# A change to a kernel

A Trainium2 kernel in raw Bass. Each change is traced through the code before it is run; then its result is given, and at the end why.

## The inputs

From the reference program:

~~~python
D_MODEL = 1024
BATCH = 1
SEQ = 256
DEPTH = 1
DEC_BATCH = 8
DEC_SEQ = 16
PAST_LEN = 512
CHUNK = 64
DK_A = 128
DV_A = 128
H_A = (D_MODEL // 2) // DV_A
QK_A = H_A * DK_A
V_A = H_A * DV_A
QKV_A = 2 * QK_A + V_A
CONV_W = 4
N_B = 64
H_B = (D_MODEL // 2) // N_B
D_B = H_B * N_B
W_LORA = 64
A_LORA = 64
G_LORA = 128
SHIFT_W = 3 * D_B + W_LORA + A_LORA + G_LORA
OFF_ALPHA = QKV_A
OFF_BETA = OFF_ALPHA + H_A
OFF_Z = OFF_BETA + H_A
OFF_RWKV = OFF_Z + V_A
OFF_MERGE = OFF_RWKV + SHIFT_W
IN_W = OFF_MERGE + 2 * D_MODEL
N_EXPERTS = 64
TOP_K = 8
N_GROUPS = 8
TOPK_GROUPS = 4
D_EXPERT = 256
D_SHARED = 256
ROUTED_SCALE = 2.5
DN_ALPHA = (2 * DEPTH) ** 0.25
DN_BETA = (8 * DEPTH) ** -0.25
LN_EPS = 1e-5
GN_EPS = 64e-5
RMS_EPS = 1e-6
kernel_name = 'hybrid_gdn_rwkv7_moe_stream_step'
~~~

The reference program's inputs, by name, type and shape:

~~~text
x_prompt: float32 [1, 256, 1024]
x_sample: float32 [8, 16, 1024]
c_prompt: float32 [1, 1024]
c_sample: float32 [8, 1024]
state_gdn_conv: float32 [1, 8, 3, 1536]
state_gdn: float32 [1, 8, 4, 128, 128]
state_rwkv_shift: float32 [1, 8, 1, 1792]
state_rwkv: float32 [1, 8, 8, 64, 64]
w_ada: float32 [1, 1024, 6144]
b_ada: float32 [1, 6144]
w_in: float32 [1, 1024, 5896]
conv_w: float32 [1, 4, 1536]
a_log: float32 [1, 4]
dt_bias: float32 [1, 4]
gdn_norm_w: float32 [1, 128]
mu_shift: float32 [1, 1792]
w0: float32 [1, 512]
w2: float32 [1, 64, 512]
a0: float32 [1, 512]
a2: float32 [1, 64, 512]
g2: float32 [1, 128, 512]
k_k: float32 [1, 512]
k_a: float32 [1, 512]
r_k: float32 [1, 8, 64]
lnx_g: float32 [1, 512]
lnx_b: float32 [1, 512]
p_a: float32 [1, 512, 1024]
p_b: float32 [1, 512, 1024]
w_o: float32 [1, 1024, 1024]
ln1_g: float32 [1, 1024]
ln1_b: float32 [1, 1024]
router_w: float32 [1, 1024, 64]
router_bias: float32 [1, 64]
we_gate: float32 [1, 64, 1024, 256]
we_up: float32 [1, 64, 1024, 256]
we_down: float32 [1, 64, 256, 1024]
ws_gate: float32 [1, 1024, 256]
ws_up: float32 [1, 1024, 256]
ws_down: float32 [1, 256, 1024]
ln2_g: float32 [1, 1024]
ln2_b: float32 [1, 1024]
~~~

## The kernel

This version passes the check below. Parts that the changes do not touch are left out, as marked.

~~~python
import concourse.bass as bass
from concourse import mybir
from contextlib import ExitStack
F32 = mybir.dt.float32
I32 = mybir.dt.int32
ALU = mybir.AluOpType
ACT = mybir.ActivationFunctionType
AX = mybir.AxisListType
P = 128
D = 1024
KC = D // P
SEQ = 256
NSEQ, LS = 8, 16
TILES = 3
T = TILES * P
HA = 4
HB, NB = 8, 64
# ... lines 18 to 20 left out
QB = QKV // P
SHIFT_W = 3 * DB + 64 + 64 + 128
RB = SHIFT_W // P
OFF_ALPHA = QKV
OFF_Z = QKV + 2 * HA
OFF_RWKV = OFF_Z + HA * P
OFF_MERGE = OFF_RWKV + SHIFT_W
# ... lines 28 to 33 left out
QW = 3 + SEQ + NSEQ * (LS + 3)
RW = 1 + SEQ + NSEQ * (LS + 1)
# ... lines 36 to 38 left out
RING = 3
# ... lines 40 to 44 left out
def hybrid_kernel(nc, x_prompt, x_sample, c_prompt, c_sample, state_gdn_conv, state_gdn,
# ... lines 46 to 51 left out
    with ctx:
# ... lines 53 to 55 left out
        def S(name):
            if name not in sems:
                sems[name] = ctx.enter_context(nc.semaphore(name))
            return sems[name]
# ... lines 60 to 68 left out
        def flat(t, n, off=0):
            names = "abcd"[:len(t.shape) - 1]
            ap = t[tuple([slice(None)] * len(t.shape))]
            if len(names) > 1:
                ap = ap.rearrange(f"p {' '.join(names)} -> p ({' '.join(names)})")
            return ap[:, off:off + n]
        ident = sb("ident", [P, P])
# ... lines 76 to 83 left out
        req_rows = sb("req_rows", [9, 2, P])
# ... lines 85 to 90 left out
        hT = sb("hT", [P, KC, T])
        cT = sb("cT", [P, KC, 9])
        modT = sb("modT", [P, 48, 9])
        qkv = sb("qkv", [P, QB, QW])
        rwp = sb("rwp", [P, RB, RW])
        zs = sb("zs", [P, TILES, DB])
        gate = sb("gate", [P, TILES, DB])
        ring = sb("ring", [P, RING, KC, 512])
# ... lines 99 to 111 left out
        NT = sb("NT", [P, 512])
        aT = sb("aT", [P, 512])
        MT = sb("MT", [P, HB, 512])
        inv = sb("inv", [P, 4, 3, 512])
        X, XT, T1, NL = inv[:, 0], inv[:, 1], inv[:, 2], inv[:, 3]
        xs = sb("xs", [P, TILES, D])
        states = sb("states", [P, 1024])
        Sg = states[:, 0:512]
# ... lines 120 to 128 left out
        h_rows = nc.dram_tensor("h_rows", [T, D], F32).ap()
        y_rows = nc.dram_tensor("y_rows", [T * N_ACT, D], F32).ap()
        c_sb = flat(gate, D)[0:9, :]
        mod_part = flat(MT, RING * 512, 1024)[0:105, :].rearrange("p (u n) -> p u n", u=RING)
# ... lines 133 to 148 left out
        DT = flat(xs, 512)
        Vt, R, vn, Kd, Ot = [flat(xs, 512, 512 * i) for i in range(1, 6)]
        gb = Ot
        vt, F3t, F4t, Zp, W1n, sp = [flat(xs, 512, 512 * i) for i in range(6)]
        Ss = flat(ring, 4096).rearrange("p (s h v) -> p s h v", s=NSEQ, h=HA)
        Zs = flat(ring, 4096, 4096).rearrange("p (s b v) -> p s b v", s=NSEQ, b=PAIRS)
        Zraw = flat(ring, 4096, 8192).rearrange("p (s b v) -> p s b v", s=NSEQ, b=PAIRS)
        sm = flat(ring, 4096, 8192).rearrange("p (a w s c) -> p a w s c", a=2, w=2, s=NSEQ)
        zout = flat(MT, 512)
        head_rows = NT[0:8, :]
        len_rows = flat(MT, T, 1792 + T)[0:8, :]
# ... lines 160 to 171 stand in the diff
        wd_ring = flat(inv, 6144).rearrange("p (a k n) -> p a k n", a=3, k=2)
        h2_tok = flat(MT, 3 * D).rearrange("p (t n) -> p t n", t=3)
        xt = flat(MT, 2 * D).rearrange("p (a n) -> p a n", a=2)
        hgT = flat(MT, 2 * D, 2 * D).rearrange("p (a k c) -> p a k c", a=2, k=KC)
        obuf = [flat(zs, D), flat(gate, D)]
        sil = flat(zs, 2 * DE, D).rearrange("p (a n) -> p a n", a=2)
        act_t = flat(gate, 2 * DE, D).rearrange("p (a n) -> p a n", a=2)
        actT = flat(rwp, 2 * DE, 4672).rearrange("p (a n) -> p a n", a=2)
        onehot = flat(qkv, 2 * TILES * P, 4096).rearrange("p (a t c) -> p a t c", a=2, t=TILES)
# ... lines 181 to 186 left out
        chosen = flat(aT, TILES * NE).rearrange("p (t e) -> p t e", t=TILES)
        y_sh = flat(F13, 3 * D).rearrange("p (t n) -> p t n", t=TILES)
        y_in = flat(ring, 3 * 4096).rearrange("p (a j n) -> p a j n", a=3, j=4)
# ... lines 190 to 195 stand in the diff
            return (6 if h % 2 == 0 else 2) + j
        def seqs(ap, n=LS):
            return ap.rearrange("p (s t) -> p s t", s=NSEQ)
        def tok(t):
            return slice(t * P, (t + 1) * P)
        def col(c):
            return par[:, c:c + 1]
        w_in_v = w_in[0].rearrange("(k p) n -> p k n", p=P)
        w_ada_v = w_ada[0].rearrange("(k p) n -> p k n", p=P)
# ... lines 205 to 213 stand in the diff
            for u in range(ROUND):
                task(0, u)
            with eng.Fori(1, full) as i:
# ... lines 217 to 226 left out
        def done(pre, name, k=0):
            shared = {"gu": 32, "wd": 16}.get(name, 0) if k == 0 else 0
# ... lines 229 to 238 left out
        def _(pool):
# ... lines 240 to 248 left out
            fill(ident[:, :], 0.0)
            where(ident[:, :], [[-1, P]], 0, 1, ALU.not_equal, 1.0)
            fill(flat(MT, RING * 512, 1024), 0.0)
# ... lines 252 to 299 left out
            pool.wait_ge(S("proj_mm"), NP_MG)
            pool.wait_ge(S("ab_mm"), 1)
            st.do(pool.memset(flat(ring, 4096, 8192), 0.0), "zraw_clear")
            for q in range(3):
                for l in range(LEVELS[q]):
                    for g in range(3):
# ... lines 306 to 308 left out
                        if l == 0 and g > 0:
                            pool.wait_ge(S("rw_mat"), HB * q + 4 * g)
# ... lines 311 to 314 left out
                        src = NT[:, :] if g == 0 else MT[:, 4 * (g - 1):4 * g, 0:P]
                        if g == 0:
                            src = src.rearrange("p (h i) -> p h i", h=4)
# ... lines 318 to 361 left out
        def _(sp_):
            def load(dst, src, name):
                sp_.dma_start(dst, src).then_inc(S(name), 16)
# ... lines 365 to 372 left out
            for b in range(QB):
                load(past_q[24 * (b % 4):24 * (b % 4 + 1), b // 4, :],
                     state_gdn_conv[0, :, :, tok(b)].rearrange("s w c -> (s w) c"), "past_in")
            with sp_.Fori(1, N_ADA // RING) as i:
                for u in range(RING):
                    sp_.wait_ge(S("ada_mm"), (i - 1) * RING + u + 1)
                    sp_.dma_start(ring[:, u], w_ada_v[:, :, bass.ds(i * (512 * RING) + 512 * u, 512)]
                                  ).then_inc(S(f"ring{u}"), 16)
            for j, (c0, w) in enumerate(RING_IN):
                n = N_ADA + j
                if j < RING:
                    sp_.wait_ge(S("ada_mm"), n - RING + 1)
                else:
                    sp_.wait_ge(S("proj_mm"), [4, 8, 12, 14, 17][j - RING])
                load(ring[:, n % RING, :, 0:w], w_in_v[:, :, c0:c0 + w], f"ring{n % RING}")
            sp_.wait_ge(S("proj_mm"), NP_MG)
            load(Ss, state_gdn[0].rearrange("s h k v -> k s h v"), "gdn_in")
            sp_.wait_ge(S("zraw_clear"), 1)
            for h in range(2):
                for s in range(NSEQ):
                    load(Zraw[64 * h:64 * h + 64, s, :, 64 * h:64 * h + 64],
                         state_rwkv[0, s, h:HB:2].rearrange("b v k -> v b k"), "rwkv_in")
# ... lines 395 to 406 left out
            n_out = 16 * (24 + 28)
            sp_.wait_ge(S("out"), n_out)
            sp_.wait_ge(S("seq_ev"), HA)
            sp_.dma_start(gdn_s[0].rearrange("s h k v -> k s h v"), Ss).then_inc(S("out"), 16)
            sp_.wait_ge(S("z_ev"), 16)
            for h in range(2):
                for s in range(NSEQ):
                    sp_.dma_start(rwkv_s[0, s, h:HB:2].rearrange("b v k -> v b k"),
# ... lines 415 to 455 stand in the diff
            def routed(pre, n_task):
                def task(i, u):
                    n = i * ROUND + u if isinstance(i, int) else None
# ... lines 459 to 464 stand in the diff
                        sp_.wait_ge(S("r_gu_mm"), NE)
                    sp_.dma_start(ring[:, slot, :, 0:DE], dyn(we_gate, e)).then_inc(S(f"r_gu{slot}"), 16)
                    sp_.dma_start(ring[:, slot, :, DE:2 * DE], dyn(we_up, e)).then_inc(S(f"r_gu{slot}"), 16)
                    if n is None or n >= 3:
                        sp_.wait_ge(S("r_dn_mm"), i * ROUND + u - 2 + done(pre, "dn_mm"))
                    elif pre == "a" and n == 2:
                        sp_.wait_ge(S("sdn_mm"), 3)
                    elif pre == "b":
# ... lines 473 to 483 left out
            for j in range(2 * TILES):
                if j >= 3:
                    sp_.wait_ge(S("y_used"), j - 2)
                load(y_in[:, j % 3], y_v[j // 2][:, 4 * (j % 2):4 * (j % 2) + 4, :], f"ring{j % 3}")
            for t in range(TILES):
                sp_.wait_ge(S("y_ready"), t + 1)
                dst = y_p[0, tok(t), :] if t < 2 else y_s.rearrange("s t d -> (s t) d")
                sp_.dma_start(dst, xs[:, t, :]).then_inc(S("out"), 16)
            sp_.wait_ge(S("out"), n_out + 48)
        @block.scalar
        def _(act):
            st = Steps(act, "act_chain")
            def load(dst, src, name):
                act.dma_start(dst, src).then_inc(S(name), 16)
            def f(out, in_, func, name=None, hold=True, **kw):
                st.do(act.activation(out, in_, func, **kw), name, hold)
# ... lines 500 to 507 left out
            load(par_a[C_ADA:C_ADA + 48, :], b_ada[0].rearrange("(b c) -> b c", c=P), "par_in")
            load(par_a[C_CONV:C_CONV + 48, :], conv_w[0].rearrange("w (b c) -> (w b) c", c=P), "par_in")
            load(par_a[C_MU:C_MU + RB, :], mu_shift[0].rearrange("(b c) -> b c", c=P), "par_in")
            for i, v in enumerate((w0[0], a0[0], k_k[0], k_a[0], r_k[0].rearrange("h n -> (h n)"))):
                load(par_b[4 * i:4 * i + 4, :], v.rearrange("(b c) -> b c", c=P), "par_in")
            load(a_neg[:, :], a_log[0].partition_broadcast(P), "row_in")
            load(dtb[:, :], dt_bias[0].partition_broadcast(P), "row_in")
            load(gnw[:, :], gdn_norm_w[0].partition_broadcast(P), "row_in")
            load(lnx[:, 0, :], lnx_g[0].partition_broadcast(P), "row_in")
            load(lnx[:, 1, :], lnx_b[0].partition_broadcast(P), "row_in")
            act.wait_ge(S("pool_chain"), n_ident[0])
            for n in range(N_ADA):
                act.wait_ge(S("ada_mm"), n + 1)
                if n >= RING:
                    act.wait_ge(S("ada_t"), n - RING + 1)
                for j in range(4):
                    rows = slice(32 * j, 32 * j + 9)
                    f(mod_part[rows, n % RING, :], bank[[3, 4, 6][n % RING]][rows, :], ACT.Copy,
                      "ada_row" if j == 3 else "act_chain", hold=False)
            load(w2a2[0:64, :], w2[0], "row_in")
            load(w2a2[64:128, :], a2[0], "row_in")
            load(g2_sb, g2[0], "row_in")
            load(w_ab[:, :, :], w_in_v[:, :, OFF_ALPHA:OFF_Z], "row_in")
            def projected(n):
                act.wait_ge(S("proj_mm"), n + 1)
                b = bank[4 + n % 4]
                row, pad = (rwp[:, n, :], 1) if n < RB else (qkv[:, n - NP_QKV, :], 3)
                f(row[:, pad:pad + SEQ], b[:, 0:SEQ], ACT.Copy, hold=False)
                f(row[:, pad + SEQ:].rearrange("p (s t) -> p s t", s=NSEQ)[:, :, pad:], seqs(b[:, SEQ:T]),
                  ACT.Copy, "proj_ev", hold=False)
# ... lines 538 to 543 stand in the diff
            act.wait_ge(S("mixed"), RB)
            f(rwp[0:64, 12, 0:T], rwp[0:64, 12, 0:T], ACT.Tanh)
            f(rwp[:, 13, 0:T], rwp[:, 13, 0:T], ACT.Sigmoid, "lora_in")
            for b in range(PAIRS):
                for w, (dst, c) in enumerate(((F1, C_W0), (F3, C_A0))):
                    act.wait_ge(S("lora_mm"), 2 * b + w + 1)
                    f(dst[:, b, :], bank[2 * (b % 2) + w][:, 0:T], ACT.Sigmoid, "lora_ev", hold=False,
                      bias=col(c + b))
            lengths(1)
            for t in range(3):
                act.wait_ge(S("proj_mm"), NP_Z + t + 1)
                f(zs[:, t, :], bank[4 + (NP_Z + t) % 4][:, :], ACT.Silu, "proj_ev", hold=False)
# ... lines 556 to 561 left out
            for t in range(3):
                act.wait_ge(S("gate_mm"), t + 1)
                f(gate[:, t, :], bank[1 + t][:, :], ACT.Copy, "gate_ev", hold=False)
            act.wait_ge(S("ab_ev"), 2)
            f(beta[:, :, :], ab[:, :, HA:2 * HA], ACT.Sigmoid, "beta")
# ... lines 567 to 580 left out
            for w in range(4):
                act.wait_ge(S("last_t"), w + 1)
                f(last_out[0:[108, 108, 108, 126][w], tok(w)], bank[w][0:[108, 108, 108, 126][w], 0:P],
                  ACT.Copy, "last_ev", hold=False)
            for i in range(8):
                act.wait_ge(S("z_turned"), i + 1)
                f(flat(ring, 512, 4096 + 512 * i), bank[4 + i % 4][:, :], ACT.Copy, "z_ev", hold=False)
            for q, t in enumerate(ORDER):
                act.wait_ge(S("gc"), q + 1)
# ... lines 590 to 595 stand in the diff
                        act.wait_ge(S("inv_t1"), n + 1)
                        if (q, l, g) == (0, 1, 2):
                            act.wait_ge(S("out"), 16 * 52)
# ... lines 599 to 605 stand in the diff
                act.wait_ge(S("w1_mm"), q + 1)
# ... lines 607 to 612 stand in the diff
                        act.wait_ge(S("z_turned"), 8 + i + 1)
# ... lines 614 to 630 stand in the diff
            f(rt[:, 0:3, :], bank[6][:, 0:3 * NE].rearrange("p (t e) -> p t e", t=3), ACT.Sigmoid, "scores", hold=False)
            for i in range(6):
                act.wait_ge(S("x_turned"), 12 + i + 1)
                f(h2_tok[:, i // 2, 512 * (i % 2):512 * (i % 2) + 512], bank[i][:, :], ACT.Copy, "h2_tok", hold=False)
            act.wait_ge(S("h2_tok"), 6)
            for t in range(3):
                load(h_rows[tok(t), :], h2_tok[:, t, :], "h_out")
            for j in range(3):
                act.wait_ge(S("sgu_mm"), j + 1)
                f(sil[:, j % 2, :], bank[6 + j % 2][:, 0:DE], ACT.Silu, "s_silu", hold=False)
                if j:
                    act.wait_ge(S("s_turn"), j)
                    f(actT[:, (j - 1) % 2, :], bank[6 + (j - 1) % 2][:, 0:2 * P], ACT.Copy, "s_actT", hold=False)
                    if j == 2:
                        act.wait_ge(S("sdn_mm"), 1)
                        for i in range(2):
                            f(y_sh[:, 0, 512 * i:512 * i + 512], bank[2 + i][:, :], ACT.Copy, "y_sh", hold=False)
            act.wait_ge(S("s_turn"), 3)
            f(actT[:, 0, :], bank[6][:, 0:2 * P], ACT.Copy, "s_actT", hold=False)
            for t in range(1, 3):
                act.wait_ge(S("sdn_mm"), t + 1)
                for i in range(2):
                    f(y_sh[:, t, 512 * i:512 * i + 512], bank[2 * (1 + t % 2) + i][:, :], ACT.Copy, "y_sh", hold=False)
            def routed(pre, n_task):
                def turned(i, u):
                    act.wait_ge(S("r_turn"), i * ROUND + u + 1 + done(pre, "turn"))
                    act.activation(hgT[:, u % 2, 0:4, :].rearrange("p k c -> p (k c)"), bank[0][:, :], ACT.Copy
                                   ).then_inc(S("r_hgA"), 1)
                def out_half(i, u):
# ... lines 660 to 662 left out
                    act.activation(obuf[u % 2][:, 0:512], bank[4][:, :], ACT.Copy).then_inc(S("r_oA"), 1)
# ... lines 664 to 687 left out
        def _(dve):
            st = Steps(dve, "dve_chain")
            V = nc.vector
            def tt(out, a, b, op, name=None, hold=True):
                st.do(V.tensor_tensor(out, a, b, op), name, hold)
# ... lines 693 to 699 left out
            def cp(out, a, name=None, hold=True):
                st.do(V.tensor_copy(out, a), name, hold)
# ... lines 702 to 721 left out
            dve.wait_ge(S("ada_t"), N_ADA)
# ... lines 723 to 725 left out
            def modulate(before, shift, scale, banks):
                for i in range(6):
                    t, k0 = i // 2, 4 * (i % 2)
                    dve.wait_ge(S("x_turned"), before + i + 1)
                    src = bank[banks[i]][:, :].rearrange("p (k t) -> p k t", k=4)
# ... lines 731 to 741 left out
            for b in range(RB):
                dve.wait_ge(S("proj_ev"), b + 1)
# ... lines 744 to 794 left out
            for b in range(QB):
# ... lines 796 to 800 left out
                dve.wait_ge(S("proj_ev"), NP_QKV + b + 1)
# ... lines 802 to 828 left out
            for q, t in enumerate(ORDER):
                kind = int(t == 2)
# ... lines 831 to 849 left out
                for h in range(HB):
                    dve.wait_ge(S("rw_mm"), HB * q + h + 1)
# ... lines 852 to 874 left out
                if t == 2:
                    for h in range(HA):
                        if h >= 2:
                            dve.wait_ge(S("seq_mm"), h - 1)
                        for w in range(2):
                            src = qkv[:, 4 * (1 - w) + h, tok(2)]
# ... lines 881 to 939 left out
                else:
                    tt(Y, Y, bank[0][:, :], ALU.add)
                    def pair_by_seq(b):
                        if b >= 2:
                            dve.wait_ge(S("seq_upd"), HA + b - 1)
                        for w, src in enumerate((sp, vt)):
                            tt(sm[:, b % 2, w], src[:, tok(b)].unsqueeze(1).broadcast_to([P, NSEQ, P]),
# ... lines 947 to 971 left out
                tt(Y2h, vt.rearrange(eight, h=8), over(bonus[:, t, :], NB), ALU.mult)
                tt(Y, Y, Y2, ALU.add)
                dve.wait_ge(S("gate_ev"), 3)
# ... lines 975 to 994 stand in the diff
                st.do(V.bn_aggr(stat[:, 1, 0:2], stat[:, 0, 0:12]))
                inv_root(stat[:, 1, 1:2], 1.0, LN_EPS, 7 + 3 * which + t)
                ts(xs[:, t, :], xs[:, t, :], stat[:, 1, 0:1], stat[:, 1, 1:2], ALU.subtract, ALU.mult)
                tt(xs[:, t, :], xs[:, t, :], ln_rows[:, 2 * which, :], ALU.mult)
                tt(xs[:, t, :], xs[:, t, :], ln_rows[:, 2 * which + 1, :], ALU.add, name)
            dve.wait_ge(S("gat_ev"), 8)
            dve.wait_ge(S("ln_in"), 16 * 6)
            dve.wait_ge(S("x_in"), 64)
            for t in range(TILES):
                dve.wait_ge(S("wo_mm"), 2 * t + 2)
                if t == 0:
                    dve.wait_ge(S("wo_mm"), 6)
                layernorm(t, [bank[[4, 5, 6, 7, 0, 1][2 * t + j]][:, :] for j in range(2)], 0, "x1")
            modulate(6, 24, 32, [2, 3, 4, 5, 6, 7])
            dve.wait_ge(S("scores"), 1)
            cp(count_up, bank[7][:, P:2 * P])
# ... lines 1011 to 1014 left out
            for t in range(TILES):
                sc, choice, tmp, m = rt[:, t, :], rt[:, 3, :], rt[:, 4, :], chosen[:, t, :]
                tt(choice, sc, r_bias, ALU.add)
# ... lines 1018 to 1046 left out
            def routed(pre, n_task):
                def spread(i, u):
                    e = expert_of(pre, i, u)
                    for t in range(TILES):
                        last = V.tensor_scalar(onehot[:, u % 2, t, :], count_up, float(first_slot(pre, u)),
                                               pos[:, t, bass.ds(e, 1)], ALU.add, ALU.is_equal)
                    last.then_inc(S("r_hot"), 1)
# ... lines 1054 to 1067 left out
                def task(i, u):
# ... lines 1069 to 1071 left out
                    if n is None or n + 3 < n_task:
                        spread(i, u + 3)
# ... lines 1074 to 1083 left out
                for u in range(3):
                    spread(0, u)
# ... lines 1086 to 1089 left out
            routed("a", NE)
            with dve.If(dve.value_load(most[0:1, 0:1], min_val=0, max_val=T) > P):
                for i in range(2):
                    dve.wait_ge(S(f"r_sc{i}"), 16 * NE // 2)
# ... lines 1094 to 1100 stand in the diff
                if j % 2:
                    t = j // 2
                    layernorm(t, [y_sh[:, t, 0:512], y_sh[:, t, 512:1024]], 1, "y_ready")
        @block.tensor
        def _(pe):
            st = Steps(pe, "pe_chain")
            mm, tr = nc.tensor.matmul, nc.tensor.transpose
            def sig(ins, name):
                st.do(ins, name, hold=False)
            pe.wait_ge(S("pool_chain"), n_ident[0])
            pe.wait_ge(S("c_silu"), 1)
            for k in range(KC):
                last = tr(bank[1][:, 9 * k:9 * k + 9], c_sb[:, tok(k)], ident[0:9, 0:9])
            sig(last, "start_t")
            def turn_x(banks, name):
                for i in range(6):
                    t, k0 = i // 2, 4 * (i % 2)
                    for k in range(4):
                        last = tr(bank[banks[i]][:, tok(k)], xs[:, t, (k0 + k) * P:(k0 + k + 1) * P], ident[:, :])
                    sig(last, name)
            pe.wait_ge(S("start_ev"), 1)
            with pe.Fori(0, N_ADA // RING) as i:
                for u in range(RING):
                    pe.wait_ge(S(f"ring{u}"), i * 16 + 16)
                    for k in range(KC):
                        last = mm(bank[[3, 4, 6][u]][32 * (k % 4):32 * (k % 4) + 9, :], cT[:, k, :],
                                  ring[:, u, k, :], start=(k < 4), stop=(k >= 4))
                    last.then_inc(S("ada_mm"), 1)
                for u in range(RING):
                    pe.wait_ge(S("ada_row"), i * RING + u + 1)
# ... lines 1131 to 1136 left out
            tr(bank[0][:, 0:110], par_a, ident[0:110, 0:110])
            sig(tr(bank[0][:, 110:130], par_b, ident[0:20, 0:20]), "start_t")
            pe.wait_ge(S("past_in"), 16 * (RB + QB))
            tr(bank[2][:, 0:112], past_r, ident[0:112, 0:112])
# ... lines 1141 to 1143 left out
            pe.wait_ge(S("x_in"), 32)
# ... lines 1145 to 1148 left out
            def ring_wait(n):
                u = n % RING
                ring_n[u] += 1
                pe.wait_ge(S(f"ring{u}"), 16 * ring_n[u])
                return u
            pe.wait_ge(S("hT"), 6)
            def project(n, u, c):
                if n >= 4:
                    pe.wait_ge(S("proj_ev"), n - 3)
                for k in range(KC):
                    last = mm(bank[4 + n % 4][:, 0:T], ring[:, u, k, tok(c)], hT[:, k, :],
                              start=(k == 0), stop=(k == KC - 1))
                sig(last, "proj_mm")
            def project_ring(j, blocks):
                u = (N_ADA + j) % RING
                if blocks[0] == 0:
                    ring_wait(N_ADA + j)
# ... lines 1166 to 1177 left out
            for b in range(PAIRS):
                for w in range(2):
# ... lines 1180 to 1183 left out
                    half = slice(64 * w, 64 * w + 64)
# ... lines 1185 to 1192 left out
            u = ring_wait(N_ADA + 4)
            for t in range(3):
                n = NP_Z + t
                pe.wait_ge(S("proj_ev"), n - 3)
# ... lines 1197 to 1206 left out
            for t in range(3):
                sig(mm(bank[1 + t][:, :], rwp[:, 13, tok(t)], g2_sb, start=True, stop=True), "gate_mm")
# ... lines 1209 to 1225 left out
            for b in range(8):
                if b >= 4:
                    pe.wait_ge(S("len_used"), PAIRS + b - 3)
                sig(mm(bank[b % 4][:, 0:T], ident[0:8, b:b + 1].broadcast_to([8, P]), len_rows,
# ... lines 1230 to 1232 left out
            for w in range(4):
                if w < 3:
                    src = last_q[:, 4 * w:4 * w + 4, :, :].rearrange("p b s w -> p (b s w)")
                else:
                    src = last_r[:, :, :].rearrange("p b s -> p (b s)")
                sig(tr(bank[w][0:src.shape[1], 0:P], src, ident[:, :]), "last_t")
            pe.wait_ge(S("rwkv_in"), 16 * 16)
            pe.wait_ge(S("proj_ev"), NP_MG)
            for i in range(8):
                if i >= 4:
                    pe.wait_ge(S("z_ev"), i - 3)
                for b in range(PAIRS):
                    last = tr(bank[4 + i % 4][:, tok(b)], Zraw[:, i, b, :], ident[:, :])
                sig(last, "z_turned")
            pe.wait_ge(S("z_ev"), 8)
# ... lines 1248 to 1257 stand in the diff
                pe.wait_ge(S("gb"), q + 1)
                for h in range(4):
                    mm(bank[6][:, tok(h)], gb[:, tok(h)], masks[:, kind, 1, :], start=True, stop=True)
                mm(bank[7][:, 0:4], masks[:, kind, 1, :], g_log[:, t, :], start=True, stop=True)
                mm(bank[7][:, 4:8], (same_seq if kind else ones)[:, :], g_log[:, t, :], start=True, stop=True)
                for h in range(4):
# ... lines 1264 to 1275 stand in the diff
                        pe.wait_ge(S("rw_mat"), HB * q + 2 * b - 2)
                    for i in range(4):
                        for j in range(2):
                            half = slice(64 * j, 64 * j + 64)
                            l_ = (F3[half, b, tok(t)], rwp[half, 4 + b, tok(t)])[i // 2]
                            r_ = (F1[half, b, tok(t)], rwp[half, b, tok(t)])[i % 2]
# ... lines 1282 to 1287 stand in the diff
                        pe.wait_ge(S("inv_nl"), n + 1)
                        if l:
                            pe.wait_ge(S("inv_x"), n - 2)
                        for h in range(4):
# ... lines 1292 to 1294 left out
                            else:
                                last = tr(bank[g][:, tok(h)], NL[:, g][:, tok(h)], ident[:, :])
# ... lines 1297 to 1309 left out
                if t < 2:
                    for h in range(4):
                        mm(bank[0][:, tok(h)], k_[h], Sg[:, tok(h)], start=True, stop=True)
                    for h in range(4):
                        mm(bank[1][:, tok(h)], q_[h], Sg[:, tok(h)], start=True, stop=True)
# ... lines 1315 to 1321 left out
                        sig(last, "seq_mm")
                for h in range(4):
                    tr(bank[2][:, tok(h)], v_[h], ident[:, :])
# ... lines 1325 to 1330 stand in the diff
                sig(last, "yr_mm")
                pe.wait_ge(S("vn"), q + 1)
                if t < 2:
# ... lines 1334 to 1338 left out
                if t == 2:
                    for h in range(4):
                        pe.wait_ge(S("seq_rhs"), h + 1)
                        if h >= 2:
                            pe.wait_ge(S("seq_ev"), h - 1)
                        for j in range(2):
                            last = mm(bank[upd_bank(h, j)][:, :], Kd[:, tok(h)],
# ... lines 1346 to 1352 stand in the diff
                    sig(last, "rt_t")
                pe.wait_ge(S("rtok"), 3 * q + 3)
                def head_cols(h):
                    return slice(NB * h, NB * h + NB)
                xt_h = [XT[:, 1 + h // 4][:, tok(h % 4)] for h in range(HB)]
# ... lines 1358 to 1376 left out
                for h in range(HB):
# ... lines 1378 to 1384 left out
                for b in range(PAIRS):
                    if t < 2:
                        mm(bank[4][:, tok(b)], rwp[:, b, tok(t)], Zp[:, tok(b)], start=True, stop=False)
                    for h in (2 * b, 2 * b + 1):
                        hc = head_cols(h)
                        mm(bank[4][:, hc], MT[:, h, P:2 * P], sp[:, hc], start=(t == 2), stop=False)
# ... lines 1391 to 1396 stand in the diff
                        if b >= 2:
                            pe.wait_ge(S("seq_ev"), HA + b - 1)
                        for j in range(2):
                            for w, tk in enumerate((F3t, F4t)):
# ... lines 1401 to 1405 left out
                    pe.wait_ge(S("branch_done"), 1)
                    for i in range(8):
                        if i >= 4:
                            pe.wait_ge(S("z_ev"), 8 + i - 3)
                        for b in range(PAIRS):
                            last = tr(bank[i % 4][:, tok(b)], Zs[:, i, b, :], ident[:, :])
# ... lines 1412 to 1417 stand in the diff
            for i in range(6):
                if i >= 3:
# ... lines 1420 to 1466 stand in the diff
            for t in range(3):
                for k in range(KC):
                    last = mm(bank[6][:, NE * t:NE * t + NE], hT[:, k, tok(t)], rw_sb[:, k, :],
                              start=(k == 0), stop=(k == KC - 1))
# ... lines 1471 to 1473 left out
            for i in range(6):
                for k in range(4):
                    last = tr(bank[i][:, tok(k)], hT[:, 4 * (i % 2) + k, tok(i // 2)], ident[:, :])
                sig(last, "x_turned")
            def s_gate_up(j):
                for k in range(KC):
                    last = mm(bank[6 + j % 2][:, :], hT[:, k, tok(j)], ring[:, 0, k, :],
                              start=(k == 0), stop=(k == KC - 1))
                sig(last, "sgu_mm")
            def s_turn(j):
                pe.wait_ge(S("s_act"), j + 1)
                for k in range(2):
                    last = tr(bank[6 + j % 2][:, tok(k)], act_t[:, j % 2, tok(k)], ident[:, :])
# ... lines 1487 to 1603 left out
~~~

## The check

Each version is built for the chip and then run in the instruction-level simulator with its race detector on. The run must end, and the outputs must be finite and agree with the reference within bounds. A version can fail by a data race, a semaphore race, a deadlock, NaN or inf, wrong values, a read of memory that it has not written, or a refusal by the build. The simulator fills memory that was never written with NaN and refuses most reads of bytes that still belong to an earlier tile. The race detector takes semaphore waits and drains, with what follows from them, as order. Queue order serves between TensorE's matmuls and transposes, except in the row-tile case below; on another engine it does not order a compute instruction's write after an earlier compute instruction's read, whatever the distance. It also counts as data races, when nothing orders them, two engines on one PSUM bank and 32-partition quadrant, reads included; two matmuls from different row tiles of one tiling mode into one bank and quadrant; and two Pool instructions in which different Q7 cores both read or both write the same 16 partitions, the cores being counted from each operand's start partition. A wait on an engine's compute instruction covers its earlier compute instructions. Most reads of SBUF or PSUM bytes last written under another tensor's name are refused, padding included.

## Change 1, to the kernel above

~~~diff
--- before.py
+++ after.py
@@ -160,12 +160,15 @@
         last_out = flat(inv, 512, 4096)
         yT = flat(inv, 2 * PAIRS * T).rearrange("p (w b t) -> p w b t", w=2, b=4)
         ga_rows = flat(inv, 2048, 3072)[0:9, :]
-        sgA = flat(qkv, 8 * T).rearrange("p (b t) -> p b t", b=8)
-        sgB = flat(rwp, 8 * T).rearrange("p (b t) -> p b t", b=8)
+        sg = flat(ring, 16 * T).rearrange("p (b t) -> p b t", b=16)
+        mg_w = [flat(ring, 2048, 16 * T + 2048 * i).rearrange("p (k n) -> p k n", k=KC) for i in range(3)]
+        pab = [flat(t, 4096).rearrange("p (k n) -> p k n", k=4) for t in (rwp, qkv)]
+        w_o_sb = [flat(ring, 4096, 8192).rearrange("p (k n) -> p k n", k=KC),
+                  flat(rwp, 4096).rearrange("p (k n) -> p k n", k=KC)]
         merged = flat(MT, 8 * T).rearrange("p (b t) -> p b t", b=8)
         mtmp = flat(MT, 2 * T, 8 * T).rearrange("p (a t) -> p a t", a=2)
-        ga_tok = flat(qkv, 4096).rearrange("p (k n) -> p k n", k=2)
-        ln_rows = flat(rwp, 4096).rearrange("p (a n) -> p a n", a=4)
+        ga_tok = [t.rearrange("p (k n) -> p k n", k=2) for t in (flat(ring, 2 * D, 16 * T), flat(rwp, 2 * D))]
+        ln_rows = flat(qkv, 4096).rearrange("p (a n) -> p a n", a=4)
         rw_sb = flat(rwp, 512, 4096).rearrange("p (a n) -> p a n", a=KC)
         r_bias = flat(rwp, NE, 4608)
         lt = flat(MT, 1024)
@@ -190,6 +193,16 @@
         bank = [ctx.enter_context(nc.psum_tensor(f"bank{i}", [P, 512], F32)) for i in range(8)]
         def rw_bank(h):
             return bank[[6, 7, 4, 5][h % 4]]
+        MG_STEPS = {(1, "kv"): [7], (1, "av"): [2, 3], (1, "ry"): [6, 7, 2],
+                    (2, "g"): [0], (2, "kq"): [1], (2, "kv"): [7], (2, "av"): [2, 3], (2, "ry"): [6, 7, 2]}
+        MG_END, mg_n = [0, 1], 0
+        for key, banks in MG_STEPS.items():
+            MG_STEPS[key] = [(mg_n + i, bk) for i, bk in enumerate(banks)]
+            mg_n += len(banks)
+        MG_END = [(mg_n + i, bk) for i, bk in enumerate(MG_END)]
+        GA_STEPS = [(which, kind, j) for which in range(2) for kind in range(2) for j in range(2)]
+        def ga_bank(i):
+            return [0, 1, 2, 3, 2, 3, 2, 3][i]
         def level_half(ap, l, odd):
             return ap.rearrange("p (b two x) -> p b two x", two=2, x=1 << l)[:, :, odd, :]
         def upd_bank(h, j):
@@ -205,9 +218,10 @@
         w_o_v = w_o[0].rearrange("(k p) n -> p k n", p=P)
         RING_IN = [(OFF_RWKV, 512), (OFF_RWKV + 512, 512), (OFF_RWKV + 1024, 512), (OFF_RWKV + 1536, 256),
                    (OFF_Z, 512), (0, 512), (512, 512), (1024, 512)]
-        MERGE_IN = [(OFF_MERGE + 512 * i, 512) for i in range(4)]
         N_ADA = 12
-        N_RING = N_ADA + len(RING_IN) + len(MERGE_IN) + 4
+        RING_BASE = [len(range(i, N_ADA + len(RING_IN), RING)) for i in range(RING)]
+        RING_MG = [RING_BASE[i] + len(range(i, 8, 3)) for i in range(RING)]
+        RING_END = [RING_MG[0] + 2, RING_MG[1] + 1, RING_MG[2] + 1]
         NP_Z, NP_QKV, NP_MG, NP_END = RB, RB + 3, RB + QB + 3, RB + QB + 3 + 16
         def rounds(eng, task, n_task):
             full = (n_task - 3) // ROUND
@@ -415,41 +429,39 @@
                                   Zraw[64 * h:64 * h + 64, s, :, 64 * h:64 * h + 64]).then_inc(S("out"), 16)
             n_out += 16 * 17
             sp_.wait_ge(S("out"), n_out)
-            merge_src = [(w_in_v[:, :, c0:c0 + w], None) for c0, w in MERGE_IN]
-            merge_src += [(w[0].rearrange("(k p) n -> p k n", p=P), 4) for w in (p_a, p_b)]
-            merge_src += [(w_o_v[:, :, 512 * i:512 * i + 512], None) for i in range(2)]
-            free = [None, None, None, ("proj_mm", NP_MG + 4), ("proj_mm", NP_MG + 8), ("proj_mm", NP_MG + 12),
-                    ("proj_mm", NP_MG + 16), ("pab_mm", 15)]
-            for j, (src, k) in enumerate(merge_src):
-                n = N_ADA + len(RING_IN) + j
-                if j == RING:
-                    sp_.wait_ge(S("branch_done"), 3)
-                    sp_.dma_start(gdn_p[0, 0].rearrange("h k v -> k h v"),
-                                  Sg[:, :].rearrange("p (h v) -> p h v", h=4)).then_inc(S("out"), 16)
-                    load(xs[:, 0:2, :], x_prompt[0].rearrange("(t p) d -> p t d", p=P), "x_in")
-                    load(xs[:, 2, :], x_sample.rearrange("s t d -> (s t) d"), "x_in")
-                    sp_.wait_ge(S("z_ev"), 17)
-                    for h in range(2):
-                        sp_.dma_start(rwkv_p[0, 0, h:HB:2].rearrange("b v k -> v b k"),
-                                      zout.rearrange("p (b k) -> p b k", b=4)[64 * h:64 * h + 64, :, 64 * h:64 * h + 64]
-                                      ).then_inc(S("out"), 16)
-                    n_out += 48
-                if free[j]:
-                    sp_.wait_ge(S(free[j][0]), free[j][1])
-                dst = ring[:, n % RING]
-                if k:
-                    dst = flat(ring, 4096, 4096 * (n % RING)).rearrange("p (k n) -> p k n", k=k)
-                load(dst, src, f"ring{n % RING}")
-            sp_.wait_ge(S("merged"), 8)
+            for i in range(8):
+                if i >= 3:
+                    sp_.wait_ge(S("proj_mm"), NP_MG + 2 * (i - 3) + 2)
+                load(mg_w[i % 3], w_in_v[:, :, OFF_MERGE + 256 * i:OFF_MERGE + 256 * (i + 1)], f"ring{i % 3}")
+            sp_.wait_ge(S("branch_done"), 3)
+            for i in range(2):
+                sp_.wait_ge(S(f"ring{i}"), 16 * RING_MG[i])
+            load(pab[0], p_a[0].rearrange("(k p) n -> p k n", p=P), "ring0")
+            load(pab[1], p_b[0].rearrange("(k p) n -> p k n", p=P), "ring1")
+            sp_.dma_start(gdn_p[0, 0].rearrange("h k v -> k h v"),
+                          Sg[:, :].rearrange("p (h v) -> p h v", h=4)).then_inc(S("out"), 16)
+            sp_.wait_ge(S("z_ev"), 17)
+            for h in range(2):
+                sp_.dma_start(rwkv_p[0, 0, h:HB:2].rearrange("b v k -> v b k"),
+                              zout.rearrange("p (b k) -> p b k", b=4)[64 * h:64 * h + 64, :, 64 * h:64 * h + 64]
+                              ).then_inc(S("out"), 16)
+            n_out += 48
+            sp_.wait_ge(S("proj_mm"), NP_END)
+            load(w_o_sb[0], w_o_v[:, :, 0:512], "ring2")
+            load(xs[:, 0:2, :], x_prompt[0].rearrange("(t p) d -> p t d", p=P), "x_in")
+            load(xs[:, 2, :], x_sample.rearrange("s t d -> (s t) d"), "x_in")
+            load(r_bias, router_bias[0].partition_broadcast(P), "ln_in")
+            load(rw_sb, router_w[0].rearrange("(k p) n -> p k n", p=P), "ln_in")
+            sp_.wait_ge(S("pa_mm"), 8)
+            load(w_o_sb[1], w_o_v[:, :, 512:1024], "ring0")
+            sp_.wait_ge(S("pb_mm"), 8)
             for i, v in enumerate((ln1_g, ln1_b, ln2_g, ln2_b)):
                 load(ln_rows[:, i, :], v[0].partition_broadcast(P), "ln_in")
-            load(r_bias, router_bias[0].partition_broadcast(P), "ln_in")
-            load(rw_sb, router_w[0].rearrange("(k p) n -> p k n", p=P), "ln_in")
             def col_w(w):
                 return w.rearrange("(k p) n -> p k n", p=P)
             def dyn(w, e):
                 return w[0, bass.ds(e, 1)].rearrange("e (k p) n -> p (e k) n", p=P)
-            sp_.wait_ge(S("wo_mm"), 6)
+            sp_.wait_ge(S("merged"), 8)
             load(ring[:, 0, :, 0:DE], col_w(ws_gate[0]), "r_gu0")
             load(ring[:, 0, :, DE:2 * DE], col_w(ws_up[0]), "r_gu0")
             load(wd_ring[:, 0], col_w(ws_down[0]), "r_wd0")
@@ -459,6 +471,9 @@
                     slot, e = weight_slot(pre, u), expert_of(pre, i, u)
                     if n is None or n >= 3:
                         sp_.wait_ge(S("r_gu_mm"), i * ROUND + u - 2 + done(pre, "gu_mm"))
+                    elif pre == "a" and n == 0:
+                        sp_.wait_ge(S("x1"), 3)
+                        sp_.wait_ge(S("gat_mm"), 8)
                     elif pre == "a" and n == 2:
                         sp_.wait_ge(S("sgu_mm"), 3)
                     elif pre == "b":
@@ -538,6 +553,12 @@
             def conv_silu(j):
                 act.wait_ge(S("conv_sum"), j + 1)
                 f(qkv[:, j, 0:T], conv_acc[:, j % 2, :], ACT.Silu, "conv_silu", hold=False)
+            def merge_gates(steps):
+                for b, bk in steps:
+                    act.wait_ge(S("proj_mm"), NP_MG + b + 1)
+                    f(sg[:, b, :], bank[bk][:, 0:T], ACT.Sigmoid, "proj_ev", hold=False)
+            def mg(q, key):
+                merge_gates(MG_STEPS.get((q, key), []))
             act.wait_ge(S("past_ev"), 2)
             for n in range(RB):
                 projected(n)
@@ -590,6 +611,10 @@
                 f(eg[:, :], gc[:, :], ACT.Exp, "decay_exp", hold=False)
                 act.wait_ge(S("dt"), q + 1)
                 f(DT, DT, ACT.Exp, "decay_exp", hold=False)
+                if q == 1:
+                    act.wait_ge(S("out"), 16 * (52 + 17))
+                mg(q, "g")
+                mg(q, "kq")
                 for l in range(1, LEVELS[q]):
                     for g in range(3):
                         n = INV0[q] + 3 * l + g
@@ -599,7 +624,9 @@
                         f(T1[:, g], bank[g][:, :], ACT.Copy, "inv_t1e", hold=False)
                 act.wait_ge(S("kv_t"), q + 1)
                 f(Vt, bank[2][:, :], ACT.Copy, "vt_a", hold=False)
+                mg(q, "kv")
                 root(stat[:, 0, 0:4], 2 * q + 1)
+                mg(q, "av")
                 for i, dst in enumerate((vt, F3t, F4t)):
                     act.wait_ge(S("rt_t"), 3 * q + i + 1)
                     f(dst, bank[[7, 0, 1][i]][:, :], ACT.Copy, "rtok", hold=False)
@@ -607,6 +634,7 @@
                 f(W1n, bank[2][:, :], ACT.Copy, "w1n", hold=False, scale=-1.0)
                 act.wait_ge(S("sp_mm"), q + 1)
                 f(sp, bank[3][:, :], ACT.Copy, "sp", hold=False)
+                mg(q, "ry")
                 root(stat[:, 1, 0:8], 2 * q + 2)
                 if t == 2:
                     for i in range(8):
@@ -614,17 +642,14 @@
                         f(flat(ring, 512, 8192 + 512 * i), bank[i % 4][:, :], ACT.Copy, "z_ev", hold=False)
             act.wait_ge(S("z_turned"), 17)
             f(zout, bank[0][:, :], ACT.Copy, "z_ev", hold=False)
-            for n in range(NP_MG, NP_END):
-                act.wait_ge(S("proj_mm"), n + 1)
-                b = n - NP_MG
-                f((sgA if b < 8 else sgB)[:, b % 8, :], bank[4 + n % 4][:, 0:T], ACT.Sigmoid, "proj_ev", hold=False)
+            merge_gates(MG_END)
             for i in range(4):
                 act.wait_ge(S("ga_t"), i + 1)
-                f(ga_rows[:, 512 * i:512 * i + 512], bank[4 + i][0:9, :], ACT.Copy, "ga_r", hold=False)
+                f(ga_rows[:, 512 * i:512 * i + 512], bank[[4, 5, 6, 4][i]][0:9, :], ACT.Copy, "ga_r", hold=False)
             act.wait_ge(S("merged"), 8)
-            for i in range(8):
+            for i, (which, kind, j) in enumerate(GA_STEPS):
                 act.wait_ge(S("gat_mm"), i + 1)
-                f(ga_tok[:, i // 4, 512 * (i % 4):512 * (i % 4) + 512], bank[i % 4][:, :], ACT.Copy, "gat_ev", hold=False)
+                f(ga_tok[which][:, kind, 512 * j:512 * j + 512], bank[ga_bank(i)][:, :], ACT.Copy, "gat_ev", hold=False)
             for t in range(3):
                 root(stat[:, 1, 1:2], 7 + t)
             act.wait_ge(S("route_mm"), 1)
@@ -975,20 +1000,20 @@
                 tt(gate[:, t, :], gate[:, t, :], Y, ALU.mult, "branch_done")
             for i in range(6):
                 dve.wait_ge(S("y_t"), i + 1)
-                cp(yT[:, i // 3, :, tok(i % 3)], bank[1 + i % 3][:, :].rearrange("p (b t) -> p b t", b=4), "yT")
+                cp(yT[:, i // 3, :, tok(i % 3)], bank[[7, 2, 3][i % 3]][:, :].rearrange("p (b t) -> p b t", b=4), "yT")
             dve.wait_ge(S("proj_ev"), NP_END)
             dve.wait_ge(S("out"), 16 * (52 + 17 + 3))
             for c in range(8):
-                dve.wait_ge(S("pab_mm"), 2 * c + 1)
-                tt(mtmp[:, 0], bank[c % 2][:, 0:T], sgA[:, c, :], ALU.mult)
-                dve.wait_ge(S("pab_mm"), 2 * c + 2)
-                tt(mtmp[:, 1], bank[2 + c % 2][:, 0:T], sgB[:, c, :], ALU.mult)
+                dve.wait_ge(S("pa_mm"), c + 1)
+                tt(mtmp[:, 0], bank[[0, 1, 4, 5][c % 4]][:, 0:T], sg[:, c, :], ALU.mult)
+                dve.wait_ge(S("pb_mm"), c + 1)
+                tt(mtmp[:, 1], bank[2 + c % 2][:, 0:T], sg[:, 8 + c, :], ALU.mult)
                 tt(merged[:, c, :], mtmp[:, 0], mtmp[:, 1], ALU.add, "merged")
             def layernorm(t, src_banks, which, name):
                 kind = int(t == 2)
                 for j in range(2):
                     half = slice(512 * j, 512 * j + 512)
-                    tt(lt[:, half], src_banks[j], ga_tok[:, kind, 1024 * which + 512 * j:1024 * which + 512 * j + 512],
+                    tt(lt[:, half], src_banks[j], ga_tok[which][:, kind, 512 * j:512 * j + 512],
                        ALU.mult)
                     stt(xs[:, t, half], xs[:, t, half], DN_ALPHA, lt[:, half], ALU.mult, ALU.add)
                     st.do(V.bn_stats(stat[:, 0, 6 * j:6 * j + 6], xs[:, t, half]))
@@ -1094,7 +1119,7 @@
                 routed("b", 2 * NE)
             dve.wait_ge(S("y_sh"), 6)
             for j in range(2 * TILES):
-                dve.wait_ge(S(f"ring{j % 3}"), 16 * (len(range(j % 3, N_RING, RING)) + j // 3 + 1))
+                dve.wait_ge(S(f"ring{j % 3}"), 16 * (RING_END[j % 3] + j // 3 + 1))
                 for i in range(4):
                     tt(y_sh[:, j // 2, :], y_sh[:, j // 2, :], y_in[:, j % 3, i, :], ALU.add,
                        "y_used" if i == 3 else None)
@@ -1248,10 +1273,27 @@
             pe.wait_ge(S("last_ev"), 4)
             pe.wait_ge(S("gdn_in"), 16)
             pe.wait_ge(S("F_ready"), 1)
+            mg_done = [0]
+            def merge_gates(steps):
+                for b, bk in steps:
+                    i = b // 2
+                    if b % 2 == 0:
+                        pe.wait_ge(S(f"ring{i % 3}"), 16 * (RING_BASE[i % 3] + i // 3 + 1))
+                    for k in range(KC):
+                        last = mm(bank[bk][:, 0:T], mg_w[i % 3][:, k, tok(b % 2)], hT[:, k, :],
+                                  start=(k == 0), stop=(k == KC - 1))
+                    sig(last, "proj_mm")
+                    mg_done[0] = NP_MG + b + 1
+            def mg(q, key):
+                merge_gates(MG_STEPS.get((q, key), []))
+            def mg_left():
+                if mg_done[0]:
+                    pe.wait_ge(S("proj_ev"), mg_done[0])
             for q, t in enumerate(ORDER):
                 kind = int(t == 2)
                 if q:
                     pe.wait_ge(S("branch_done"), q)
+                mg_left()
                 q_ = [qkv[:, h, tok(t)] for h in range(4)]
                 k_ = [qkv[:, 4 + h, tok(t)] for h in range(4)]
                 v_ = [qkv[:, 8 + h, tok(t)] for h in range(4)]
@@ -1264,12 +1306,14 @@
                     last = mm(bank[7][:, 8 + 8 * h:16 + 8 * h], gb[:, tok(h)],
                               seq_rows[:, :] if kind else ones[:, 0:8], start=True, stop=True)
                 sig(last, "g_mm")
+                mg(q, "g")
                 pe.wait_ge(S("dt"), q + 1)
                 for h in range(4):
                     mm(bank[6][:, tok(h)], k_[h], k_[h], start=True, stop=True)
                 for h in range(4):
                     last = mm(bank[7][:, tok(h)], k_[h], q_[h], start=True, stop=True)
                 sig(last, "kq_mm")
+                mg(q, "kq")
                 pe.wait_ge(S("gdn_mat"), q + 1)
                 for b in range(PAIRS):
                     if b >= 2:
@@ -1282,6 +1326,7 @@
                             last = mm(rw_bank(2 * b + j)[:, tok(i)], l_, r_, start=True, stop=True)
                             if i == 3:
                                 sig(last, "rw_mm")
+                mg_left()
                 for l in range(LEVELS[q]):
                     for g in range(3):
                         n = INV0[q] + 3 * l + g
@@ -1325,6 +1370,7 @@
                 for h in range(4):
                     last = tr(bank[3][:, tok(h)], k_[h], ident[:, :])
                 sig(last, "kv_t")
+                mg(q, "kv")
                 pe.wait_ge(S("R"), q + 1)
                 for h in range(4):
                     last = mm(bank[4][:, tok(h)], XT[:, 0][:, tok(h)], R[:, tok(h)], start=True, stop=True)
@@ -1346,7 +1392,9 @@
                                       sm[:, h % 2, 0, 4 * j:4 * j + 4, :].rearrange("p s v -> p (s v)"),
                                       start=True, stop=True)
                         sig(last, "seq_upd")
+                mg(q, "av")
                 pe.wait_ge(S("gdn_done"), q + 1)
+                mg_left()
                 for i, src in enumerate((rwp[:, 8:12, :], F3, rwp[:, 4:8, :])):
                     for b in range(PAIRS):
                         last = tr(bank[[7, 0, 1][i]][:, tok(b)], src[:, b, tok(t)], ident[:, :])
@@ -1391,6 +1439,7 @@
                         last = mm(bank[4][:, hc], MT[:, h, 3 * P:4 * P], vt[:, hc], start=False,
                                   stop=(t == 2 or h % 2 == 1))
                 sig(last, "ry_mm")
+                mg(q, "ry")
                 if t == 2:
                     for b in range(PAIRS):
                         pe.wait_ge(S("seq_rhs"), HA + b + 1)
@@ -1412,6 +1461,7 @@
                         sig(last, "z_turned")
                     pe.wait_ge(S("z_ev"), 16)
             pe.wait_ge(S("branch_done"), 3)
+            mg_left()
             for b in range(PAIRS):
                 last = tr(bank[0][:, tok(b)], Zb[:, tok(b)], ident[:, :])
             sig(last, "z_turned")
@@ -1420,47 +1470,56 @@
                     pe.wait_ge(S("yT"), i - 2)
                 src = (zs if i < 3 else gate)[:, i % 3, :]
                 for b in range(4):
-                    last = tr(bank[1 + i % 3][:, tok(b)], src[:, tok(b)], ident[:, :])
+                    last = tr(bank[[7, 2, 3][i % 3]][:, tok(b)], src[:, tok(b)], ident[:, :])
                 sig(last, "y_t")
-            n = NP_MG
-            for j in range(4):
-                u = ring_wait(N_ADA + len(RING_IN) + j)
-                for c in range(4):
-                    project(n, u, c)
-                    n += 1
+            pe.wait_ge(S("z_ev"), 17)
+            merge_gates(MG_END)
+            for i in range(4):
+                for b in range(4):
+                    last = tr(bank[[4, 5, 6, 4][i]][0:9, tok(b)], modT[:, [16, 20, 40, 44][i] + b, :], ident[:, :])
+                sig(last, "ga_t")
+                if i == 2:
+                    pe.wait_ge(S("ga_r"), 1)
             pe.wait_ge(S("yT"), 6)
-            pe.wait_ge(S("z_ev"), 17)
-            ua = ring_wait(N_ADA + len(RING_IN) + 4)
-            ub = ring_wait(N_ADA + len(RING_IN) + 5)
+            mg_left()
+            pe.wait_ge(S("ga_r"), 4)
+            pe.wait_ge(S("ring0"), 16 * (RING_MG[0] + 1))
+            def by_p(w, c, bk):
+                for k in range(4):
+                    last = mm(bank[bk][:, 0:T], pab[w][:, k, tok(c)], yT[:, w, k, :], start=(k == 0), stop=(k == 3))
+                sig(last, "pb_mm" if w else "pa_mm")
+            for c in range(4):
+                by_p(0, c, [0, 1, 4, 5][c])
+            pe.wait_ge(S("ring1"), 16 * (RING_MG[1] + 1))
             for c in range(8):
                 if c >= 2:
                     pe.wait_ge(S("merged"), c - 1)
-                for w, u in enumerate((ua, ub)):
-                    pv = flat(ring, 4096, 4096 * u).rearrange("p (k n) -> p k n", k=4)
-                    for k in range(4):
-                        last = mm(bank[2 * w + c % 2][:, 0:T], pv[:, k, tok(c)], yT[:, w, k, :],
-                                  start=(k == 0), stop=(k == 3))
-                    sig(last, "pab_mm")
-            pe.wait_ge(S("proj_ev"), NP_END)
+                by_p(1, c, 2 + c % 2)
+                if c < 4:
+                    pe.wait_ge(S("merged"), c + 1)
+                    by_p(0, c + 4, [0, 1, 4, 5][c])
+            pe.wait_ge(S("merged"), 8)
+            def spread(i):
+                which, kind, j = GA_STEPS[i]
+                if i >= 6:
+                    pe.wait_ge(S("gat_ev"), i - 1)
+                sig(mm(bank[ga_bank(i)][:, :], req_rows[:, kind, :], ga_rows[:, 512 * (2 * which + j):][:, 0:512],
+                       start=True, stop=True), "gat_mm")
             for i in range(4):
-                for b in range(4):
-                    last = tr(bank[4 + i][0:9, tok(b)], modT[:, [16, 20, 40, 44][i] + b, :], ident[:, :])
-                sig(last, "ga_t")
-            pe.wait_ge(S("ga_r"), 4)
-            pe.wait_ge(S("merged"), 8)
-            for i in range(8):
-                if i >= 4:
-                    pe.wait_ge(S("gat_ev"), i - 3)
-                sig(mm(bank[i % 4][:, :], req_rows[:, i // 4, :], ga_rows[:, 512 * (i % 4):512 * (i % 4) + 512],
-                       start=True, stop=True), "gat_mm")
-            pe.wait_ge(S("gat_ev"), 8)
-            uo = [ring_wait(N_ADA + len(RING_IN) + 6 + i) for i in range(2)]
+                spread(i)
+            pe.wait_ge(S("ring2"), 16 * (RING_MG[2] + 1))
+            pe.wait_ge(S("ring0"), 16 * (RING_MG[0] + 2))
             for t in range(3):
+                if t == 2:
+                    pe.wait_ge(S("gat_ev"), 4)
                 for i in range(2):
                     for k in range(KC):
-                        last = mm(bank[[4, 5, 6, 7, 0, 1][2 * t + i]][:, :], merged[:, k, tok(t)], ring[:, uo[i], k, :],
+                        last = mm(bank[[4, 5, 6, 7, 0, 1][2 * t + i]][:, :], merged[:, k, tok(t)], w_o_sb[i][:, k, :],
                                   start=(k == 0), stop=(k == KC - 1))
                     sig(last, "wo_mm")
+            for i in range(4, 8):
+                spread(i)
+            pe.wait_ge(S("gat_ev"), 8)
             pe.wait_ge(S("x1"), 3)
             turn_x([2, 3, 4, 5, 6, 7], "x_turned")
             pe.wait_ge(S("hT"), 12)
~~~

### Trace

1. The diff, in order.
   - Aliases: sg is ring 0..6144; mg_w is three slots at ring 6144, 8192 and 10240; pab is rwp and qkv 0..4096; w_o_sb is ring 8192..12288 and rwp 0..4096; ga_tok is ring 6144..8192 and rwp 0..2048; ln_rows is qkv.
   - Tables: MG_STEPS, MG_END, GA_STEPS, ga_bank, RING_BASE, RING_MG, RING_END.
   - SP: eight merge loads, pab, w_o, earlier router loads, later ln_rows. The shared-expert loads move to merged 8, and n == 0 gains two waits.
   - ACT: merge sigmoids inside the tile loop, an out wait, the ga_rows banks, ga_tok.
   - DVE: yT banks, pa_mm/pb_mm, the ga_tok index, ring counts.
   - PE: merge_gates and mg_left in the loop, y_t banks, ga_t earlier, by_p, spread around wo.

2. Counts. RB = 14 and QB = 12, so NP_MG = 29 and NP_END = 45. MG_STEPS numbers 1+2+3+1+1+1+2+3 = 14 steps, b = 0..13, and MG_END gives 14 and 15. The dict order equals the run order. RING_BASE = [7,7,6] over n = 0..19, RING_MG = [10,10,8], RING_END = [12,11,9]. Loads after the merge: ring0 gets pab[0] and w_o_sb[1] (12), ring1 gets pab[1] (11), ring2 gets w_o_sb[0] (9). These agree with the DVE's y_in waits.

3. Can two loads in flight share a ring semaphore? Load i = 3 waits proj_mm 31, and PE met ring0 >= 128 before b = 0. Load i = 7 waits proj_mm 39, so i = 4 is consumed. Before pab, SP waits ring0 and ring1 at RING_MG. w_o_sb[0] follows proj_mm 45, after i = 5 was consumed. w_o_sb[1] follows pa_mm 8, which is behind PE's ring0 >= 176. No count can be filled by a later load.

4. Do mg_w and sg overwrite live Ss, Zs or Zraw? The SP loads come after out >= 16*(52+17) = 1104, so the state reads by DMA are finished. The rwkv_s outputs follow z_ev 16, which follows PE's transposes of Zs, after branch_done 1. ACT writes sg only after the same value: "if q == 1: act.wait_ge(S("out"), 16 * (52 + 17))". The next out increments come from gdn_p, issued after SP's own wait. sg (ending at 6144) and mg_w (ending at 12288 = 3*8*512) are disjoint. Each slot is reloaded only after both of its blocks: i = 3 after b = 1, i = 6 after b = 7, i = 7 after b = 9.

5. Deadlock in the loop? At q = 1, PE does b = 0 after kv_t; its weights depend only on q = 0 work. ACT handles it after vt_a and before root, whose DVE request needs PE's later yr_mm, and PE does not stall on ACT there. mg av comes after vn on PE and after root on ACT; PE's mg_left then waits for proj_ev 32, which ACT gives without rt_t. At q = 2, b = 6 precedes PE's dt wait; ACT has already given the exps before mg "g". b = 7 follows kq_mm, and mg_left precedes the inversion. b = 6 needs load i = 3, gated by b = 1; b = 12 needs i = 6, gated by b = 7. All advance.

6. Banks in the loop.
   - kv, bank 7: the rw products there were read by rw_mat. Pool waits rw_mat 8q+8 for g = 2, and PE waits inv_nl from that, so the reads are ordered.
   - av, banks 2 and 3: Vt is evacuated before R. The read of bank 3 for Kd is in omitted lines; PE has waited vn. The t < 2 state-update bank is also omitted, so its disjointness cannot be shown here.
   - ry, banks 6, 7 and 2: vt left bank 7 under rtok and W1n left bank 2 before sp. The update that follows is omitted too.
   - g and kq, banks 0 and 1: these follow branch_done 2 and mg_left. The mg_left calls before rt_t, before the inversion and at the loop top close reuse of evacuated banks.

7. Tail banks. After branch_done 3, mg_left waits proj_ev 43. zout uses bank 0; PE then waits z_ev 17 before b = 14 in bank 0. y_t uses 7, 2, 3, with yT i-2 before reuse. ga_t uses 4, 5, 6, 4, and after i = 2 PE waits ga_r 1, so bank 4 is free. Before by_p, yT 6, proj_ev 45 and ga_r 4 hold. pa c = 0..3 take 0, 1, 4, 5; pa 4 into bank 0 follows merged 1, and pa 7 into bank 5 follows merged 4. pb 2 into bank 2 follows merged 1. DVE needs pa c+1 and pb c+1: merged 1 needs pa 0 and pb 0, both issued before PE waits. No cycle.

8. Gate spreading. After merged 8, steps 0..3 fill banks 0..3; wo t = 0 and 1 use 4..7, and t = 2 waits gat_ev 4 before banks 0 and 1. Steps 4 and 5 reuse banks 2 and 3 after that same wait; i = 6 waits gat_ev 5 and i = 7 waits 6. turn_x comes after gat_ev 8 and x1 3. The slice 512*(2*which+j) and ga_tok[which][:, kind, 512*j] equal the old columns 1024*which + 512*j, so values are kept.

9. Does ga_tok[1] trample w_o_sb[1] in rwp? ACT writes it from gat_mm 5 on, and spread(4) follows all wo matmuls on PE. The Trainium skill's TensorE page says matmuls start and complete in program order, so that count covers the reads of w_o_sb[1]. ga_tok[0] at ring 6144 follows merged 8, past the last use of mg_w[0].

10. DMA targets. pab follows branch_done 3, when the branch products are read. rw_sb and r_bias sit at rwp 4096..4672, beyond pab[0] and w_o_sb[1]. ln_rows enters qkv after pb_mm 8; six ln_in loads match 16*6. w_o_sb[0] follows proj_mm 45, with mg_w[1] and mg_w[2] read. xs is reloaded after the same count, and x_in reaches 64.

11. Shared-expert loads at merged 8: ring 0..4096 held sg, whose DVE reads end with merged 8. wd_ring[:,0] is inv 0..2048, part of yT, read before pb_mm 8. ga_rows is inv 3072..5120, inside wd_ring slots 1 and 2; the n == 0 branch waits x1 3 and gat_mm 8 before any routed load. The same waits protect ga_tok[0] and w_o_sb[0]. zout against merged: DVE keeps out >= 16*72, met by the three 16s after 69.

12. Could ln_rows or ga_tok[1] be damaged before the second layernorm? onehot starts at qkv 4096 and actT at rwp 4672, outside both. lt overlaps merged in MT, but wo_mm 6 at t == 0 still guards it. Operands stay legal: matmul outputs are 384 or 512 fp32, one bank, with SBUF inputs.

13. No fault appears in the printed lines. The riskiest new access is the merge product put into banks 2, 3, 6 and 7 in mid-tile, closed by vn, rtok and the mg_left waits, apart from the omitted state-update lines. The riskiest SBUF overlay is ga_tok[1] on w_o_sb[1], closed by gat_mm 5 after wo. The forecast is a pass, with the omitted banks as the remaining doubt.

Verdict before the run: it passes the check (chance of passing: 80 in 100).

### Result

The version passed the check.

## Why change 1 passed

A near version failed with a semaphore race:

~~~text
SemaphoreRace: PE (I-7021) waits for semaphore $123 ring1 >= 160, which can be met by SP (I-1034) (incremented it to 160) and also by SP (I-1037) (incremented it to 176): on hardware the wait may pass after either.
~~~

From that version to this one:

~~~diff
--- before.py
+++ after.py
@@ -435,4 +435,6 @@
                 load(mg_w[i % 3], w_in_v[:, :, OFF_MERGE + 256 * i:OFF_MERGE + 256 * (i + 1)], f"ring{i % 3}")
             sp_.wait_ge(S("branch_done"), 3)
+            for i in range(2):
+                sp_.wait_ge(S(f"ring{i}"), 16 * RING_MG[i])
             load(pab[0], p_a[0].rearrange("(k p) n -> p k n", p=P), "ring0")
             load(pab[1], p_b[0].rearrange("(k p) n -> p k n", p=P), "ring1")
~~~

The weakest point was ring1 between the last merge-gate load and `pab[1]`. `RING_BASE[1]` is 7, and loads i = 1, 4 and 7 raise ring1 to 128, 144 and 160. PE takes load 7 for b = 14 in `merge_gates(MG_END)`, with a wait for 16 * (7 + 2 + 1) = 160. That stands after PE's own `branch_done` 3, the same event that releases SP to load `pab`.

In the near version nothing made SP see load 7 complete before it issued `pab[1]`, which takes ring1 to 176. The message says that PE's wait for 160 can be met by either increment; the instructions are likely PE's wait for b = 14, load 7 and the `pab[1]` load.

This version adds `sp_.wait_ge(S(f"ring{i}"), 16 * RING_MG[i])` with `RING_MG[1]` = 10. Load 7 has therefore landed in full before `pab[1]` starts.

The deciding rule is in the message and in the Trainium skill's DMA page: two DMAs in flight on one semaphore can fill each other's count, because up to 16 engines finish independently. On a chip, matmuls could then read merge weights that had not landed (not run).

The trace in hindsight. The forecast was right. Step 3 decided it: it names "Before pab, SP waits ring0 and ring1 at RING_MG", exactly the added lines. It does not spell out that PE's wait for 160 at b = 14 is the one exposed. Step 6 rests partly on left-out lines, the Kd read of bank 3 and the bank of the t < 2 state update; the pass settles those doubts for the simulator, not for the chip.

To carry over. When a prefetch is moved so that two DMAs share one semaphore and a wait names the first one's count alone, check that the issuing queue waits for the first one's full count, for its consumer, or for an event that follows either, before it issues the second. A release event that the consumer's own wait comes after gives no such order by itself.
